# Stick-breaking attention layer with norms, gating, and input and output projections

A Trainium2 kernel in raw Bass, and a series of changes to it. Each change is traced through the code, then its result is given.

The kernel normalises x, projects it to q, k, v and a gate for eight pairs of heads, applies stick-breaking attention, and multiplies by the output weights before a final norm. Each float32 operand of a projection is held as a float32r high part and a low remainder, and `project` sums three matmul passes over them. Every pair runs in sixteen slots in which PE does scores, transposes and projections, ACT and DVE evacuate PSUM and split values, DVE runs the scan, and Pool forms products. Small buffers such as `stage`, `o_split`, `gate` and `newton` are reused throughout. Counting semaphores such as `qk_split`, `stage_ready`, `o_lo` and `out_ready` are the only order between engines.

## The inputs

The reference program's inputs, by name, type and shape:

~~~text
x: float32 [1, 1024, 1024]
norm_g: float32 [1, 1024]
sb_w_in: float32 [1, 1024, 4096]
sb_w_out: float32 [1, 1024, 1024]
hg_w_in: float32 [0, 1024, 4096]
hg_lb_logits: float32 [1, 1024]
hg_norm_g: float32 [0, 1024]
hg_w_out: float32 [0, 1024, 1024]
m2_w_in: float32 [0, 1024, 6176]
m2_conv_w: float32 [0, 4, 4096]
m2_conv_b: float32 [0, 4096]
m2_dt_bias: float32 [0, 32]
m2_a_log: float32 [0, 32]
m2_d: float32 [0, 32]
m2_norm_g: float32 [0, 2048]
m2_w_out: float32 [0, 2048, 1024]
ret_w_in: float32 [0, 1024, 6144]
ret_w_out: float32 [0, 2048, 1024]
final_g: float32 [1024]
~~~

## The kernel

This version passes the check below. Parts that the changes do not touch are left out, as marked.

~~~python
from contextlib import ExitStack
import concourse.bass as bass
from concourse import mybir
ALU = mybir.AluOpType
ACT = mybir.ActivationFunctionType
F32 = mybir.dt.float32
F32R = mybir.dt.float32r
U8 = mybir.dt.uint8
P = 128
D = 1024
S = 1024
HEADS = 16
HD = D // HEADS
PAIRS = HEADS // 2
KB = D // P
HALF = 512
GQ = HALF // P
SLOTS = 16
EPS = 1e-6
SCALE = HD ** -0.5
UNITS0 = 3
T_PER_PAIR, AV_PER_PAIR = 26, 24
# ... lines 23 to 36 left out
STEADY, LAST = plan(True), plan(False)
FIRST_SKIPS = 8
def t_base(p):
    if isinstance(p, int) and p == PAIRS:
        return t_base(PAIRS - 1) + T_PER_PAIR - 2
    return T_PER_PAIR * p + (2 - FIRST_SKIPS)
def av_base(p):
    return AV_PER_PAIR * p - FIRST_SKIPS
def is_last(p):
    return isinstance(p, int) and p == PAIRS - 1
def is_tail(p):
    return isinstance(p, int) and p == PAIRS
def is_first(p):
    return isinstance(p, int) and p == 0
def wait(eng, sem, value):
    if not isinstance(value, int) or value > 0:
        eng.wait_ge(sem, value)
def units_at(p, s):
    if isinstance(p, int) and (p == 0 and s < 4 or p == PAIRS and s >= 4):
        return []
    return (LAST if isinstance(p, int) and p >= PAIRS - 1 else STEADY)[s][1]
def av_at(p, s):
    if s > 0:
        return units_at(p, s - 1)
    return [] if is_first(p) else [(-1, -1, 1, 0, GQ - 1)]
def v_t_at(p, s):
    return None if isinstance(p, int) and p >= PAIRS - 1 else STEADY[s][0]
def proj_slots(p):
    return range(SLOTS // 2) if is_last(p) else range(SLOTS)
def proj_part(p, s):
    if is_last(p):
        return s // 4, 2 * (s % 4), 2 * (s % 4) + 1
    return (s % 4) // 2, 4 * (s % 2), 4 * (s % 2) + 3
def kind_of(p, s):
    return "g" if is_last(p) else "kvqg"[s // 4]
def evac_at(p, s):
    if s % 2 or is_tail(p) or (is_first(p) and s == 0):
        return None
    number = 2 * UNITS0 + 8 * p + s // 2 - 1
    if s == 0:
        return "g", 1, number
    if is_last(p):
        return ("g", s // 4 - 1, 2 * UNITS0 + 8 * p + s // 4 - 1) if s in (4, 8) else None
    return kind_of(p, s - 1), ((s - 1) % 4) // 2, number
def gate_at(p, s):
    evac = evac_at(p, s)
    if not evac or evac[0] != "g":
        return None
    return evac[1], 2 * p - 1 if s == 0 else 2 * p + evac[1]
PROLOGUE = (("k", 0), ("v", 0), ("k", 1), ("v", 1), ("q", 0), ("q", 1))
X_ACT = [(3, 0), (3, 1), (6, 0), (7, 0), (6, 1), (7, 1)]
X_DVE = [(0, 0), (1, 0), (2, 0), (0, 1), (1, 1), (2, 1), (4, 0), (5, 0), (4, 1), (5, 1)]
X_SCALED = {piece: (of, at + 1) for of, pieces in enumerate((X_DVE, X_ACT)) for at, piece in enumerate(pieces)}
XT_BEHIND = 3
WARM_UP = 34
BANKS = 5
LAST_TILE = 2 * KB - 1
PIECES = (slice(0, HALF // 2), slice(HALF // 2, HALF))
ACT_COLS = 344
def pieces_of(n):
    return PIECES if n == LAST_TILE else (slice(0, HALF),)
PARTIAL_TILES = 3
ORDER = [*range(PARTIAL_TILES, KB), *range(PARTIAL_TILES), *range(KB, 2 * KB)]
EARLY = [(n, b) for n in [*range(PARTIAL_TILES), *ORDER[:BANKS]] for b in range(PAIRS - 1)]
EARLY_BY_SLOT = {(PAIRS - 1, s): n for s, n in zip(range(8, 16), (7, 3, 2, 2, 4, 3, 4, 3))}
EARLY_BY_SLOT |= {(PAIRS, s): 4 for s in range(5)}
X_COUNT = [sum(ORDER[m] >= PARTIAL_TILES for m in range(at % 4, at + 1, 4)) for at in range(2 * KB)]
PARTIAL_SLOTS = (8, 11, 13)
WO_RING = 4
WO_BY_SLOT = {1: (0,), 2: (1,), 3: (2,), 4: (3,), 5: (4,), 6: (5,), 7: (6,), 9: (7,)}
LATE_LO = 8
WO_TAIL = {1: (8, 9), 2: (10,), 3: (11,), 4: (12, 13)}
WO_AFTER = (14, 15)
LATE_GATES = {1: 0, 10: 4, 11: 8}
def z_offset(i):
    return 2 * P if P * (i + 1) == HALF + P else 0
def stick_breaking_layer(nc, x, norm_g, w_in, w_out, final_g, out):
    o_hi_dram = nc.dram_tensor("o_hi_scratch", [PAIRS, P, S], F32).ap()
    o_lo_dram = nc.dram_tensor("o_lo_scratch", [PAIRS, P, S], F32).ap()
    with ExitStack() as ctx:
        def sb(name, shape, dt=F32):
            return ctx.enter_context(nc.sbuf_tensor(name, shape, dt))
        def ps(name, shape, dt=F32):
            return ctx.enter_context(nc.psum_tensor(name, shape, dt))
        def sem(name):
            return ctx.enter_context(nc.semaphore(name))
# ... lines 123 to 141 left out
        with nc.sbuf_tensor("w_split", [P, 2, 2, KB, P], F32R) as w_split:
# ... lines 143 to 147 left out
        def x_piece(b, part):
            return x_blocks[b][:, part * HALF:(part + 1) * HALF]
        def q_of(par, hh):
            return arena[:, par, 0, hh * S:(hh + 1) * S]
        def k_of(par, hh, swapped):
            return arena[:, par, 2 if swapped else 1, hh * S:(hh + 1) * S]
        def v_of(par):
            return arena[:, par, 3, :].rearrange("p (b x d) -> p b x d", b=KB, x=4)
        def w_out_of(half, hl):
            return arena[:, half, 2 * hl:2 * hl + 2, :].rearrange("p a (b n) -> p (a b) n", n=HALF)
# ... lines 158 to 224 left out
        def wait_wo(eng, n):
            eng.wait_ge(wo_loaded[n % WO_RING], 16 * (n // WO_RING + 1))
            eng.wait_ge(z_ready, SLOTS * (PAIRS - 1 + n // KB))
        def wait_values(eng, n):
            if n % KB >= KB // 2:
                eng.wait_ge(av_done, AV_PER_PAIR * (PAIRS - 1 + n // KB))
        def wo_lo_part(engine, n):
            engine.tensor_tensor(w_out_of(n // KB, 1)[:, n % KB, :], wo_raw[:, n % WO_RING, :],
                                 w_out_of(n // KB, 0)[:, n % KB, :].bitcast(F32), ALU.subtract
                                 ).then_inc(wo_ready, 1)
        def home_of(n):
            return w_raw[:, n, :] if n < 2 else stage[:, n - 2, :]
        def squares_of(n, piece):
            column = n if piece == 0 else KB
            return ssq[:, column:column + 1]
        y_half = a_g[1][:, :, :].rearrange("p a (b n) -> p (a b) n", b=2)
        def y_of(n):
            return y_half[:, n, :] if n < KB else gate[:, (n % 2) * HALF:(n % 2 + 1) * HALF]
        def out_of(b):
            return [stage[:, 0, :], stage[:, 1, :]] if b % 2 else [oT[:, 0:HALF], oT[:, HALF:S]]
        last_out = stage[:, :, :].rearrange("p a n -> p (a n)")
        def split_of(p, half):
            if is_tail(p):
                cols = slice(half * HALF, (half + 1) * HALF)
                return hT[:, 0, PAIRS - 1, cols], hT[:, 1, PAIRS - 1, cols]
            return o_split[:, 0, :], o_split[:, 1, :]
        def load_x_block(eng, b):
            eng.dma_start(x_blocks[b], x[b * P:(b + 1) * P, :]).then_inc(x_loaded[b], 16)
# ... lines 253 to 264 left out
        def _(sp):
# ... lines 266 to 289 left out
            def slot(p, par, s):
                if s % 4 < 2 and not (isinstance(p, int) and p >= PAIRS - 1):
                    m = s // 4
                    columns = p + (2 * KB + 1, 1, 3 * KB, KB + 2)[m]
                    load_w(2 * (UNITS0 + 1 + m) + 8 * p + s % 4, s % 4, s % 4, columns)
                if s in (3, 7) and not is_first(p) and not is_tail(p):
                    half = s // 4
                    sp.wait_ge(o_lo, 2 * p - 1 + half)
                    for dram, hl in ((o_hi_dram, 0), (o_lo_dram, 1)):
                        sp.dma_start(dram[bass.ds(p - 1, 1), :, half * HALF:(half + 1) * HALF]
                                     .rearrange("a p n -> (a p) n"),
                                     o_split[:, hl, :].bitcast(F32)).then_inc(o_stored, 16)
                if s == 5 and not (isinstance(p, int) and p >= PAIRS - 1):
                    swap_k(p + 1, 1 - par)
# ... lines 304 to 316 left out
            def load_wo(n):
                if n == 0:
                    sp.wait_ge(proj_done, 2 * UNITS0 + 8 * (PAIRS - 1))
                wait(sp, wo_ready, n - WO_RING + 1)
                sp.dma_start(wo_raw[:, n % WO_RING, :], wo_v[n % KB, :, (n // KB) * HALF:(n // KB + 1) * HALF]
                             ).then_inc(wo_loaded[n % WO_RING], 16)
            def load_o(half, b):
                cols = slice(half * HALF, (half + 1) * HALF)
                for dram, hl in ((o_hi_dram, 0), (o_lo_dram, 1)):
                    sp.dma_start(hT[:, hl, b, cols].bitcast(F32), dram[b, :, cols]).then_inc(o_loaded[half][b], 16)
            def load_xs(n):
                if n < 2:
                    sp.wait_ge(w_ready, 2 * UNITS0 + 2 + 8 * (PAIRS - 1))
                else:
                    sp.wait_ge(gate_ready, 2 * PAIRS - 3 + n)
                sp.dma_start(home_of(n), x[n * P:(n + 1) * P, 0:HALF]).then_inc(xs_loaded[n], 16)
            for n in range(WO_RING + 1):
                load_wo(n)
            slot(PAIRS - 1, 1, 3)
            load_wo(5)
            sp.wait_ge(proj_done, 2 * UNITS0 + 8 * (PAIRS - 1) + 1)
            sp.wait_ge(o_stored, 64 * (PAIRS - 2))
            for b in range(3):
                load_o(0, b)
            load_wo(6)
            for b in range(3, PAIRS - 2):
                load_o(0, b)
            sp.wait_ge(o_stored, 64 * (PAIRS - 2) + 32)
            load_o(0, PAIRS - 2)
            load_xs(0)
            load_wo(7)
            load_xs(1)
            slot(PAIRS - 1, 1, 7)
            sp.wait_ge(proj_done, 2 * UNITS0 + 8 * (PAIRS - 1) + 2)
            sp.wait_ge(o_stored, 64 * (PAIRS - 1))
            for b in range(PAIRS - 1):
                load_o(1, b)
                if b == 3:
                    load_xs(2)
            def load_x(n):
                wait(sp, y_sum, n - 3)
                if n == 0:
                    sp.wait_ge(t_done, t_base(PAIRS))
                if ORDER[n] < PARTIAL_TILES:
                    return
                b, nh = ORDER[n] % KB, ORDER[n] // KB
                sp.dma_start(a_g[0][:, n % 4, :], x[b * P:(b + 1) * P, nh * HALF:(nh + 1) * HALF]
                             ).then_inc(xr_loaded[n % 4], 16)
            for n in range(KB, KB + WO_RING):
                load_wo(n)
            sp.wait_ge(a_ready, SLOTS * PAIRS)
            sp.dma_start(rest[:, 1, 0:S], final_g.rearrange("(a n) -> a n", a=1).to_broadcast([P, S])
                         ).then_inc(fg_loaded, 16)
            for n in range(4):
                load_x(n)
            for n in range(KB + WO_RING, 2 * KB):
                load_wo(n)
            for n in range(4, 2 * KB):
                load_x(n)
            sp.wait_ge(out_ready, KB)
            sp.dma_start(out[S - P:S, ACT_COLS:S], last_out[:, ACT_COLS:S]).then_inc(stored[(KB - 1) % 2], 16)
        @block.tensor
        def _(pe):
            def project_pass(ring, bank, half, b, n):
                wl, hl = ((0, 0), (0, 1), (1, 0))[n]
                return nc.tensor.matmul(bank[:, :], w_split[:, ring, wl, b, :],
                                        hT[:, hl, b, half * HALF:(half + 1) * HALF],
                                        start=(b == 0 and n == 0), stop=(b == KB - 1 and n == 2))
            def project(ring, bank, half, b):
                for n in range(3):
                    mm = project_pass(ring, bank, half, b, n)
                return mm
            def transpose_v(t_index, t_bank, half_index, buf):
                pe.wait_ge(stage_ready, half_index + 1)
                wait(pe, t_lo, t_index - 1)
                for b in range(GQ):
                    last = nc.tensor.transpose(t_ps[t_bank][:, b * P:(b + 1) * P],
                                               stage[:, buf, b * P:(b + 1) * P], ident[:, :])
                last.then_inc(t_done, 1)
            def transpose_x(n):
                half, b = n // KB, n % KB
                wait(pe, xt_lo, n - 3)
                for i in range(4):
                    scaled, count = X_SCALED[4 * half + i, b // GQ]
                    pe.wait_ge((x_scaled, x_scaled_act)[scaled], count)
                    last = nc.tensor.transpose(z_banks[n % 4][:, i * P:(i + 1) * P],
                                               x_blocks[4 * half + i][:, b * P:(b + 1) * P], ident[:, :])
# ... lines 404 to 410 left out
            def project_first():
                for part in range(2):
                    pe.wait_ge(w_hi, part + 1)
                    for b in range(GQ * part, GQ * part + GQ):
                        pe.wait_ge(xt_hi, b + 1)
                        project_pass(0, proj_ps, 0, b, 0)
                        if b % GQ:
                            pe.wait_ge(xt_lo, b)
                            project_pass(0, proj_ps, 0, b - 1, 1)
                            if part == 0:
                                transpose_x(b + 3)
                    pe.wait_ge(xt_lo, GQ * part + GQ)
                    project_pass(0, proj_ps, 0, GQ * part + GQ - 1, 1)
                    if part == 0:
# ... lines 425 to 454 left out
            early = list(EARLY)
            def project_out(n, b, piece=0):
                nh, tokens = n // KB, slice((n % KB) * P, (n % KB + 1) * P)
                at = ORDER.index(n) + piece
# ... lines 459 to 464 left out
                if n in (0, GQ) and b < PAIRS - 1:
                    pe.wait_ge(o_loaded[n // GQ][b], 32)
                if n == ORDER[0] and b == PAIRS - 1:
                    pe.wait_ge(o_lo, 2 * PAIRS)
                if b == first:
                    if n == 0 and partial:
                        pe.wait_ge(stage_ready, 2 * UNITS0 + 8 * (PAIRS - 1) + 2)
                    elif partial or at == 0:
                        pe.wait_ge(partial_sum, n)
# ... lines 474 to 482 left out
                    mm.then_inc(partial_done, 1)
                return mm
            def scores(p, par, s):
                hh, i = s // 8, s % 8
                width = P * (i + 1)
                if s == 0:
                    pe.wait_ge(qk_split, 4 * p + 4)
                    pe.wait_ge(k_swapped, 64 * p + 64)
                    if is_first(p):
                        pe.wait_ge(xt_lo, 2 * KB)
                wait(pe, beta_ready, SLOTS * p + s - 1)
                z, q, first = z_ps[s % 2], q_of(par, hh)[:, i * P:(i + 1) * P], z_offset(i)
                for c in range(0, first + width, HALF):
                    c0, c1 = max(c, first), min(c + HALF, first + max(width, 2 * P))
                    for swapped in (False, True):
                        mm = nc.tensor.matmul(z[:, c0:c1], q, k_of(par, hh, swapped)[:, c0 - first:c1 - first],
                                              start=not swapped, stop=swapped)
                mm.then_inc(z_ready, 1)
            def project_part(p, s):
                half, b0, b1 = proj_part(p, s)
                unit = 0 if is_last(p) else s // 4
                if half == 0:
                    pe.wait_ge(w_ready, 2 * UNITS0 + 8 * p + 2 * unit + b0 // 4 + 1)
                if b0 == 0:
                    pe.wait_ge(stage_ready, 2 * UNITS0 + 8 * p + 2 * unit + half - (is_first(p) and s == 0))
                for b in range(b0, b1 + 1):
                    mm = project((UNITS0 + unit) % 2, proj_ps, half, b)
                if b1 == KB - 1:
                    mm.then_inc(proj_done, 1)
            def slot(p, par, s):
                q_late = is_first(p) and s == 0
                if q_late:
                    project_part(p, s)
                if not is_tail(p):
                    for block in {0: (s, s + 1), 1: ()}.get(s % 8, (s,)):
                        scores(p, par, block)
                if v_t_at(p, s) is not None:
                    t = v_t_at(p, s)
                    transpose_v(t_base(p) + t, t % 2, 2 * UNITS0 + 8 * p + 2 + (s == 8), int(s == 8))
                if not is_tail(p) and s in proj_slots(p) and not q_late:
                    project_part(p, s)
                if isinstance(p, int):
                    for _ in range(EARLY_BY_SLOT.get((p, s), 0)):
                        project_out(*early.pop(0))
                for t, av, ahh, grp, j in av_at(p, s):
                    apar = 1 - par if s < 5 else par
                    pe.wait_ge(t_lo, t_base(p) + t + 1)
                    if j == 0:
                        group = {1: -1, 5: 0, 9: 1, 13: 2}[s]
                        wait(pe, o_summed, 4 * p + group)
                    rel = max(0, j - GQ * grp)
                    for hl in range(2):
                        if rel == GQ - 1:
                            c, moving = HALF - 2 * P, aT_pad[:, hl, :]
                        else:
                            c = rel * P
                            moving = aT[:, av % 2, hl, c:HALF]
                        mm = nc.tensor.matmul(o_ps[:, c:HALF], v_of(apar)[:, j, 2 * ahh:2 * ahh + 2, :]
                                              .rearrange("p x d -> p (x d)"), moving,
                                              start=(j == 0 and hl == 0),
                                              stop=(j == GQ * (grp + 1) - 1 and hl == 1))
                    mm.then_inc(av_done, 1)
                for t, av, thh, grp, j in units_at(p, s):
                    wait(pe, t_lo, t_base(p) + t - 1)
                    if j == 0:
                        pe.wait_ge(a_ready, SLOTS * p + (0 if s < 4 else 4 * (s // 4)))
                    for i2 in range(max(0, j - GQ * grp), GQ):
                        last = nc.tensor.transpose(t_ps[t % 2][:, i2 * P:(i2 + 1) * P],
                                                   a_g[grp][:, i2, j * P:(j + 1) * P], ident[:, :])
                    last.then_inc(t_done, 1)
# ... lines 553 to 561 left out
        def _(act):
# ... lines 563 to 567 left out
            def root(cols, ready, count):
                act.wait_ge(ready, count)
                nc.scalar.activation(rstd[:, cols], ssq[:, cols], ACT.Abs_reciprocal_sqrt, scale=1.0 / D,
                                     bias=eps_col[:, :]).then_inc(root_ready, 1)
            nc.scalar.activation(newton[:, 0:1], eps_col[:, :], ACT.Abs_reciprocal_sqrt).then_inc(table_loaded, 1)
            def square_x(n, b):
                act.wait_ge(x_loaded[b], 16)
# ... lines 575 to 577 left out
            def hi_x(n):
                half, b = n // KB, n % KB
                act.wait_ge(xt_done, n + 1)
                nc.scalar.activation(hT[:, 0, b, half * HALF:(half + 1) * HALF], z_banks[n % 4][:, :],
                                     ACT.Copy, scale=g_col[:, b:b + 1]).then_inc(xt_hi, 1)
# ... lines 583 to 601 left out
            def v_hi(par, half, t_index, t_bank):
                act.wait_ge(t_done, t_index + 1)
                nc.scalar.activation(v_of(par)[:, GQ * half:GQ * half + GQ, 0:4:3, :],
                                     t_ps[t_bank][:, :].rearrange("p (b x d) -> p b x d", b=GQ, x=2),
                                     ACT.Copy).then_inc(t_hi, 1)
            def to_stage(bank, h, buf):
                act.wait_ge(proj_done, h + 1)
                nc.scalar.activation(stage[:, buf, :], bank[:, :], ACT.Copy).then_inc(stage_ready, 1)
            for h, (kind, half) in enumerate(PROLOGUE):
                if h in (2, 4):
                    act.wait_ge(qk_split, h // 2)
                if h in (3, 5):
                    act.wait_ge(t_done, h // 2)
                to_stage((proj_ps, o_ps)[h % 2], h, h % 2)
                if h == 0:
                    for n in range(KB, 2 * KB):
                        hi_x(n)
                if h in (3, 5):
                    v_hi(0, h // 2 - 1, h // 2 - 1, h // 2 - 1)
            def heads_hi(kind, par, half):
                cols = slice(half * HALF, (half + 1) * HALF)
                for hh in range(2):
                    rows = slice(HD * hh, HD * hh + HD)
                    to = q_of(par, hh) if kind == "q" else k_of(par, hh, False)
                    last = nc.scalar.activation(to[rows, cols], stage[rows, half, :], ACT.Copy)
                last.then_inc(qk_hi, 1)
            def split_hi_w(ring, part, unit):
                act.wait_ge(proj_done, 2 * unit - 2)
                act.wait_ge(w_loaded[part], 16 * unit + 16)
                nc.scalar.activation(w_split[:, ring, 0, 4 * part:4 * part + 4, :],
                                     w_raw[:, part, :].rearrange("p (b n) -> p b n", b=4), ACT.Copy
                                     ).then_inc(w_hi, 1)
            act.wait_ge(w_hi, 2 * UNITS0 + 2)
            def slot(p, par, s):
                evac = evac_at(p, s)
                if evac:
                    kind, half, h = evac
                    if kind == "g" and (s == 0 or not is_last(p)):
                        act.wait_ge(qk_split, 4 * p + (4 if s == 0 else 7 + half))
                    elif kind == "v":
                        act.wait_ge(qk_split, 4 * p + 5 + half)
                    elif kind == "q":
                        act.wait_ge(t_done, t_base(p) + STEADY[8 if half else 6][0] + 1)
                    elif is_first(p):
                        act.wait_ge(qk_split, 3 + half)
                    else:
                        act.wait_ge(gate_ready, 2 * p - 1 + half)
                    to_stage(proj_ps, h, half)
                    if kind in "kq":
                        act.wait_ge(stage_ready, h + 1)
                        heads_hi(kind, 1 - par, half)
                if gate_at(p, s):
                    half, number = gate_at(p, s)
                    act.wait_ge(stage_ready, evac[2] + 1)
                    wait(act, o_gated, number - 1)
                    nc.scalar.activation(gate[:, half * HALF:(half + 1) * HALF], stage[:, half, :],
                                         ACT.Sigmoid).then_inc(gate_sig, 1)
                if s % 4 == 1 and av_at(p, s - 1) and (not is_tail(p) or s < 9):
                    _, av, ohh, grp, _ = av_at(p, s - 1)[-1]
                    act.wait_ge(av_done, av_base(p) + av + 1)
                    if ohh == 0:
                        wait(act, o_lo, 2 * p - 1 + grp)
                    rows = slice(HD * ohh, HD * ohh + HD)
                    other = slice(HD - HD * ohh, 2 * HD - HD * ohh)
                    nc.scalar.activation(oT[rows, grp * HALF:(grp + 1) * HALF], o_ps[other, :],
                                         ACT.Copy).then_inc(o_shift, 1)
                for t, av, _, grp, j in (units_at(p, s - 1) if s else av_at(p, 0)):
                    rel = max(0, j - GQ * grp)
                    act.wait_ge(t_done, t_base(p) + t + 1)
                    wait(act, av_done, av_base(p) + av - 1)
                    to = aT_pad[:, 0, P:2 * P] if rel == GQ - 1 else aT[:, av % 2, 0, rel * P:HALF]
                    nc.scalar.activation(to, t_ps[t % 2][:, rel * P:HALF], ACT.Copy).then_inc(t_hi, 1)
                if s in (2, 6) and not is_first(p):
                    half = s // 4
                    act.wait_ge(o_gated, 2 * p - 1 + half)
                    if not is_tail(p):
                        wait(act, o_stored, 64 * (p - 1) + 32 * half)
                    nc.scalar.activation(split_of(p, half)[0], oT[:, half * HALF:(half + 1) * HALF],
                                         ACT.Copy).then_inc(o_hi, 1)
                if is_tail(p):
                    return
# ... lines 683 to 701 left out
            for at, n in enumerate(ORDER):
                for piece, cols in enumerate(pieces_of(n)):
                    act.wait_ge(y_sum, at + piece + 1)
                    wait(act, y_squared, at + piece)
                    nc.scalar.activation(rest[:, 0, cols], y_of(n)[:, cols], ACT.Square,
                                         accum_out=squares_of(n, piece)).then_inc(y_squared, 1)
                if n >= KB:
                    b = n - KB
                    act.wait_ge(y_squared, at + piece + 1)
                    act.wait_ge(base_ready, b + 1 + piece)
                    nc.scalar.activation(rstd[:, b:b + 1], squares_of(n, piece), ACT.Abs_reciprocal_sqrt, scale=1.0 / D,
                                         bias=mean_sq[:, b:b + 1]).then_inc(root_ready, 1)
                    act.wait_ge(y_weighted, 2 * b + 1)
                    if b < KB - 1:
# ... lines 716 to 718 left out
                        act.wait_ge(out_ready_act, b + 1)
                        act.dma_start(out[b * P:(b + 1) * P, 0:HALF], out_of(b)[0]).then_inc(stored[b % 2], 16)
                        act.wait_ge(out_ready, b + 1)
                        act.dma_start(out[b * P:(b + 1) * P, HALF:S], out_of(b)[1]).then_inc(stored[b % 2], 16)
                        continue
                    act.wait_ge(root_ready, 2 + KB)
# ... lines 725 to 727 left out
                    act.wait_ge(rstd_ready, 3 * (b + 2) + 2)
                    nc.scalar.activation(last_out[:, 0:ACT_COLS], last_out[:, 0:ACT_COLS], ACT.Copy,
                                         scale=newton[:, b:b + 1]).then_inc(out_ready_act, 1)
                    act.wait_ge(out_ready_act, KB)
                    act.dma_start(out[S - P:S, 0:ACT_COLS], last_out[:, 0:ACT_COLS]).then_inc(stored[b % 2], 16)
            for odd in range(2):
                act.wait_ge(stored[odd], 16 * KB)
        @block.vector
        def _(dve):
            def split_hi_w(ring, part):
                nc.vector.tensor_copy(w_split[:, ring, 0, 4 * part:4 * part + 4, :],
                                      w_raw[:, part, :].rearrange("p (b n) -> p b n", b=4)).then_inc(w_hi, 1)
            def rsqrt(cols, n):
                r, m, t = rstd[:, cols], mean_sq[:, cols], newton[:, cols]
                nc.vector.tensor_scalar(m, ssq[:, cols], 1.0 / D, EPS, ALU.mult, ALU.add).then_inc(mean_ready, 1)
                dve.wait_ge(root_ready, n + 1)
                dve.wait_ge(mean_ready, n + 1)
                nc.vector.tensor_tensor(t, r, r, ALU.mult).then_inc(rstd_ready, 1)
                dve.wait_ge(rstd_ready, 3 * n + 1)
                nc.vector.scalar_tensor_tensor(t, t, -0.5, m, ALU.mult, ALU.mult).then_inc(rstd_ready, 1)
                dve.wait_ge(rstd_ready, 3 * n + 2)
                nc.vector.scalar_tensor_tensor(r, t, 1.5, r, ALU.add, ALU.mult).then_inc(rstd_ready, 1)
                dve.wait_ge(rstd_ready, 3 * n + 3)
            nc.vector.memset(aT_pad[:, :, 0:P].bitcast(F32), 0.0)
# ... lines 752 to 758 left out
            def scale_x(pieces):
                for b, part in pieces:
                    nc.vector.tensor_scalar(x_piece(b, part), x_piece(b, part), rstd[:, b:b + 1], None,
                                            ALU.mult).then_inc(x_scaled, 1)
            def lo_x(n):
                half, b = n // KB, n % KB
# ... lines 765 to 769 left out
            def next_w(n):
                dve.wait_ge(w_loaded[n % 2], 16 * (n // 2 + 1))
                split_hi_w((n // 2) % 2, n % 2)
# ... lines 773 to 794 left out
            def heads_hi(kind, par, half, h, buf):
                dve.wait_ge(stage_ready, h + 1)
                cols = slice(half * HALF, (half + 1) * HALF)
                for hh in range(2):
                    rows = slice(HD * hh, HD * hh + HD)
                    to = q_of(par, hh) if kind == "q" else k_of(par, hh, False)
                    last = nc.vector.tensor_copy(to[rows, cols], stage[rows, buf, :])
                last.then_inc(qk_hi, 1)
            def heads_lo(kind, par, half, buf, count):
                dve.wait_ge(qk_hi, count)
                cols = slice(half * HALF, (half + 1) * HALF)
                for hh in range(2):
# ... lines 807 to 809 left out
                    last = nc.vector.tensor_tensor(to[other, cols], stage[rows, buf, :],
                                                   to[rows, cols].bitcast(F32), ALU.subtract)
                last.then_inc(qk_split, 1)
            def v_lo(par, half, t_index, t_bank):
                dve.wait_ge(t_hi, t_index + 1)
                blocks = slice(GQ * half, GQ * half + GQ)
                nc.vector.tensor_tensor(v_of(par)[:, blocks, 1:3, :],
                                        t_ps[t_bank][:, :].rearrange("p (b x d) -> p b x d", b=GQ, x=2),
                                        v_of(par)[:, blocks, 0:4:3, :].bitcast(F32), ALU.subtract
                                        ).then_inc(t_lo, 1)
# ... lines 820 to 834 left out
            def wo_hi_part(n):
                wait_wo(dve, n)
                nc.vector.tensor_copy(w_out_of(n // KB, 0)[:, n % KB, :], wo_raw[:, n % WO_RING, :]).then_inc(wo_hi, 1)
            def gate_product(half, number):
                dve.wait_ge(gate_sig, number + 1)
                cols = slice(half * HALF, (half + 1) * HALF)
                nc.vector.tensor_tensor(gate[:, cols], stage[:, half, :], gate[:, cols], ALU.mult
                                        ).then_inc(gate_ready, 1)
            def out_lo(p, half):
                dve.wait_ge(o_hi, 2 * p - 1 + half)
                hi, lo = split_of(p, half)
                nc.vector.tensor_tensor(lo, oT[:, half * HALF:(half + 1) * HALF], hi.bitcast(F32),
                                        ALU.subtract).then_inc(o_lo, 1)
            def heads_out(p, s):
                if s % 4 == 1 and av_at(p, s - 1) and (not is_tail(p) or s < 9):
                    _, _, ohh, grp, _ = av_at(p, s - 1)[-1]
                    group = {1: -1, 5: 0, 9: 1, 13: 2}[s]
                    dve.wait_ge(o_shift, 4 * p + group)
                    rows = slice(HD * ohh, HD * ohh + HD)
                    cols = slice(grp * HALF, (grp + 1) * HALF)
                    nc.vector.tensor_tensor(oT[rows, cols], o_ps[rows, :], oT[rows, cols], ALU.add
                                            ).then_inc(o_summed, 1)
                for t, av, _, grp, j in (units_at(p, s - 1) if s else av_at(p, 0)):
                    rel = max(0, j - GQ * grp)
                    dve.wait_ge(t_hi, t_base(p) + t + 1)
                    if rel == GQ - 1:
                        hi, lo = aT_pad[:, 0, P:2 * P], aT_pad[:, 1, P:2 * P]
                    else:
                        hi, lo = aT[:, av % 2, 0, rel * P:HALF], aT[:, av % 2, 1, rel * P:HALF]
                    nc.vector.tensor_tensor(lo, t_ps[t % 2][:, rel * P:HALF], hi.bitcast(F32), ALU.subtract
                                            ).then_inc(t_lo, 1)
            def slot(p, par, s):
                if is_last(p):
                    heads_out(p, s)
                evac = evac_at(p, s)
                if evac:
                    kind, half, h = evac
                    if kind in "kq":
                        heads_lo(kind, 1 - par, half, half, 4 * p + 5 + half + (2 if kind == "q" else 0))
                if gate_at(p, s) and not is_last(p):
                    gate_product(*gate_at(p, s))
                if not is_last(p):
                    heads_out(p, s)
                if s in (2, 6) and not is_first(p) and not (is_last(p) and s == 6):
                    out_lo(p, s // 4)
                if is_tail(p):
                    for n in WO_TAIL.get(s, ()):
                        wo_hi_part(n)
                    return
                width = P * (s % 8 + 1)
                span = rest[:, s % 2, S - 1:(S - 1 - width if width < S else None):-1]
                if is_first(p) and s == 0:
                    dve.wait_ge(restart_ready, 1)
                dve.wait_ge(rest_ready, SLOTS * p + s + 1)
                nc.vector.tensor_tensor_scan(span, span, restart[:, S - 1:(S - 1 - width if width < S else None):-1],
                                             0.0, ALU.mult, ALU.max).then_inc(scan_done, 1)
                if v_t_at(p, s) is not None:
                    t = v_t_at(p, s)
                    v_lo(1 - par, s // 8, t_base(p) + t, t % 2)
                if is_last(p) and s == LATE_LO:
                    out_lo(p, 1)
                if is_last(p) and s in LATE_GATES:
                    gate_product(*gate_at(p, LATE_GATES[s]))
                if is_last(p):
                    for n in WO_BY_SLOT.get(s, ()):
                        dve.wait_ge(wo_hi, n + 1)
                        wait_values(dve, n)
                        wo_lo_part(nc.vector, n)
                if is_last(p) and s in PARTIAL_SLOTS:
                    n = PARTIAL_SLOTS.index(s)
                    dve.wait_ge(partial_done, n + 1)
                    dve.wait_ge(xs_loaded[n], 16)
                    nc.vector.tensor_tensor(home_of(n), proj_ps[:, :], home_of(n), ALU.add
                                            ).then_inc(partial_sum, 1)
            over_pairs(dve, slot)
            def weigh(b, half, cols=slice(0, HALF), whole=True):
                mm = nc.vector.tensor_tensor(out_of(b)[half][:, cols], y_of(b + KB * half)[:, cols],
                                             rest[:, 1, half * HALF + cols.start:half * HALF + cols.stop], ALU.mult)
                if whole:
                    mm.then_inc(y_weighted, 1)
            for at, n in enumerate(ORDER):
# ... lines 916 to 918 left out
                if n >= KB:
                    if b == 0:
                        dve.wait_ge(fg_loaded, 16)
                    wait(dve, stored[b % 2], 32 * (b // 2))
                    dve.wait_ge(y_sum, at)
                    weigh(b, 0)
# ... lines 925 to 934 left out
                for piece, cols in enumerate(pieces_of(n)):
                    dve.wait_ge(y_done, at + piece + 1)
                    nc.vector.tensor_tensor(y_of(n)[:, cols], y_banks[(at + piece) % BANKS][:, cols],
                                            addend[:, cols], ALU.add).then_inc(y_sum, 1)
                    if n < KB:
                        continue
                    dve.wait_ge(y_sum, at + piece + 1)
                    weigh(b, 1, cols, piece + 1 == len(pieces_of(n)))
                    if n == LAST_TILE and piece == 0:
# ... lines 944 to 950 left out
                r, t, total = rstd[:, b:b + 1], newton[:, b:b + 1], ssq[:, b:b + 1]
                dve.wait_ge(y_squared, at + piece + 1)
                dve.wait_ge(base_ready, b + 1 + piece)
                nc.vector.scalar_tensor_tensor(total, squares_of(n, piece), 1.0 / D, mean_sq[:, b:b + 1],
                                               ALU.mult, ALU.add).then_inc(total_ready, 1)
                done = 3 * (b + 2)
                dve.wait_ge(root_ready, 2 + b + 1)
                dve.wait_ge(total_ready, b + 1)
                nc.vector.scalar_tensor_tensor(t, r, r, total, ALU.mult, ALU.mult).then_inc(rstd_ready, 1)
                dve.wait_ge(rstd_ready, done + 1)
                nc.vector.tensor_scalar(t, t, -0.5, 1.5, ALU.mult, ALU.add).then_inc(rstd_ready, 1)
                dve.wait_ge(rstd_ready, done + 2)
                dve.wait_ge(y_weighted, 2 * b + 2)
                if n == LAST_TILE:
                    nc.vector.tensor_scalar(last_out[:, ACT_COLS:S], last_out[:, ACT_COLS:S], r, t,
                                            ALU.mult, ALU.mult).then_inc(out_ready, 1)
                    continue
                nc.vector.tensor_tensor(r, r, t, ALU.mult).then_inc(rstd_ready, 1)
                dve.wait_ge(rstd_ready, done + 3)
                nc.vector.tensor_scalar(out_of(b)[1], out_of(b)[1], r, None, ALU.mult).then_inc(out_ready, 1)
        @block.gpsimd
        def _(pool):
            pool.dma_start(g_col[:, :], norm_g).then_inc(g_loaded, 16)
            nc.gpsimd.memset(ident[:, :], 0.0).then_inc(zeros_ready, 1)
            pool.wait_ge(zeros_ready, 1)
            nc.gpsimd.affine_select(out=ident[:, :], in_=ident[:, :], compare_op=ALU.not_equal, fill=1.0, base=0,
                                    pattern=[[-1, P]], channel_multiplier=1).then_inc(consts_ready, 1)
            nc.gpsimd.memset(restart[:, 0:S - P], 0)
            pool.wait_ge(consts_ready, 2)
            nc.gpsimd.tensor_copy(restart[:, S - P:S], ident[:, :]).then_inc(restart_ready, 1)
            def lo_w(n, ring, part):
                pool.wait_ge(w_hi, n + 1)
                to = w_split[:, ring, :, 4 * part:4 * part + 4, :]
                nc.gpsimd.tensor_tensor(to[:, 1], w_raw[:, part, :].rearrange("p (b n) -> p b n", b=4),
                                        to[:, 0].bitcast(F32), ALU.subtract).then_inc(w_ready, 1)
            for n in range(2 * UNITS0 + 2):
                if n == 0:
                    pool.wait_ge(x_scaled, 6)
                lo_w(n, (n // 2) % 2, n % 2)
            def wo_lo_late(n):
                pool.wait_ge(wo_hi, n + 1)
                wait_values(pool, n)
                wo_lo_part(nc.gpsimd, n)
            def slot(p, par, s):
                if s in (1, 5) and not is_first(p):
                    half = s // 4
                    pool.wait_ge(o_summed, 4 * p - 1 + half)
                    pool.wait_ge(gate_ready, 2 * p - 1 + half)
                    cols = slice(half * HALF, (half + 1) * HALF)
                    nc.gpsimd.tensor_tensor(oT[:, cols], oT[:, cols], gate[:, cols], ALU.mult
                                            ).then_inc(o_gated, 1)
                if is_tail(p):
                    for n in WO_TAIL.get(s, ()):
                        if n < KB + KB // 2:
                            wo_lo_late(n)
                    return
                i = s % 8
                width = P * (i + 1)
                a = a_g[i // GQ][:, i % GQ, 0:width]
                if is_first(p) and s == 0:
                    pool.wait_ge(consts_ready, 2)
                pool.wait_ge(beta_ready, SLOTS * p + s + 1)
                pool.wait_ge(scan_done, SLOTS * p + s + 1)
                nc.gpsimd.tensor_tensor(a, a, rest[:, s % 2, S + 1 - width:S + 1], ALU.mult
                                        ).then_inc(a_ready, 1)
                if s % 2 and not is_last(p):
                    part = s % 4 // 2
                    lo_w(2 * (UNITS0 + 4 * p + s // 4 + 1) + part, (UNITS0 + 1 + s // 4) % 2, part)
            over_pairs(pool, slot)
            for n in range(KB + KB // 2, 2 * KB):
                wo_lo_late(n)
def kernel(**inputs):
# ... lines 1023 to 1035 left out
    aps = {name: nc.dram_tensor(name, a.shape, F32, kind="ExternalInput").ap() for name, a in arrays.items()}
    out = nc.dram_tensor("out", [S, D], F32, kind="ExternalOutput").ap()
# ... lines 1038 to 1041 left out
~~~

## The check

Each version is built for the chip and then run in the instruction-level simulator with its race detector on. The run must end, and the outputs must be finite and agree with the reference within bounds. A version can fail by a data race (a PSUM bank conflict among them), a semaphore race, a deadlock, NaN or inf, wrong values, a read of memory that it has not written, or a refusal by the build. The simulator fills memory that was never written with NaN and refuses most reads of bytes that still belong to an earlier tile.

## Change 1, to the kernel above

~~~diff
--- before.py
+++ after.py
@@ -93,6 +93,7 @@
 LAST_TILE = 2 * KB - 1
 PIECES = (slice(0, HALF // 2), slice(HALF // 2, HALF))
 ACT_COLS = 344
+LAST_PIECES = (slice(ACT_COLS, 684), slice(684, S))
 def pieces_of(n):
     return PIECES if n == LAST_TILE else (slice(0, HALF),)
 PARTIAL_TILES = 3
@@ -373,8 +374,9 @@
                 load_wo(n)
             for n in range(4, 2 * KB):
                 load_x(n)
-            sp.wait_ge(out_ready, KB)
-            sp.dma_start(out[S - P:S, ACT_COLS:S], last_out[:, ACT_COLS:S]).then_inc(stored[(KB - 1) % 2], 16)
+            for piece, cols in enumerate(LAST_PIECES):
+                sp.wait_ge(out_ready, KB + piece)
+                sp.dma_start(out[S - P:S, cols], last_out[:, cols]).then_inc(stored[(KB - 1) % 2], 16)
         @block.tensor
         def _(pe):
             def project_pass(ring, bank, half, b, n):
@@ -486,10 +488,12 @@
                 hh, i = s // 8, s % 8
                 width = P * (i + 1)
                 if s == 0:
-                    pe.wait_ge(qk_split, 4 * p + 4)
+                    pe.wait_ge(qk_split, 4 * p + (3 if is_first(p) else 4))
                     pe.wait_ge(k_swapped, 64 * p + 64)
                     if is_first(p):
                         pe.wait_ge(xt_lo, 2 * KB)
+                if is_first(p) and s == GQ:
+                    pe.wait_ge(qk_split, 4)
                 wait(pe, beta_ready, SLOTS * p + s - 1)
                 z, q, first = z_ps[s % 2], q_of(par, hh)[:, i * P:(i + 1) * P], z_offset(i)
                 for c in range(0, first + width, HALF):
@@ -510,16 +514,13 @@
                 if b1 == KB - 1:
                     mm.then_inc(proj_done, 1)
             def slot(p, par, s):
-                q_late = is_first(p) and s == 0
-                if q_late:
-                    project_part(p, s)
                 if not is_tail(p):
                     for block in {0: (s, s + 1), 1: ()}.get(s % 8, (s,)):
                         scores(p, par, block)
                 if v_t_at(p, s) is not None:
                     t = v_t_at(p, s)
                     transpose_v(t_base(p) + t, t % 2, 2 * UNITS0 + 8 * p + 2 + (s == 8), int(s == 8))
-                if not is_tail(p) and s in proj_slots(p) and not q_late:
+                if not is_tail(p) and s in proj_slots(p):
                     project_part(p, s)
                 if isinstance(p, int):
                     for _ in range(EARLY_BY_SLOT.get((p, s), 0)):
@@ -616,6 +617,8 @@
                 if h == 0:
                     for n in range(KB, 2 * KB):
                         hi_x(n)
+                if h == 2:
+                    nc.scalar.activation(newton[:, 0:1], eps_col[:, :], ACT.Sigmoid)
                 if h in (3, 5):
                     v_hi(0, h // 2 - 1, h // 2 - 1, h // 2 - 1)
             def heads_hi(kind, par, half):
@@ -731,7 +734,7 @@
                     act.wait_ge(out_ready_act, KB)
                     act.dma_start(out[S - P:S, 0:ACT_COLS], last_out[:, 0:ACT_COLS]).then_inc(stored[b % 2], 16)
             for odd in range(2):
-                act.wait_ge(stored[odd], 16 * KB)
+                act.wait_ge(stored[odd], 16 * (KB + odd))
         @block.vector
         def _(dve):
             def split_hi_w(ring, part):
@@ -962,8 +965,9 @@
                 dve.wait_ge(rstd_ready, done + 2)
                 dve.wait_ge(y_weighted, 2 * b + 2)
                 if n == LAST_TILE:
-                    nc.vector.tensor_scalar(last_out[:, ACT_COLS:S], last_out[:, ACT_COLS:S], r, t,
-                                            ALU.mult, ALU.mult).then_inc(out_ready, 1)
+                    for cols in LAST_PIECES:
+                        nc.vector.tensor_scalar(last_out[:, cols], last_out[:, cols], r, t,
+                                                ALU.mult, ALU.mult).then_inc(out_ready, 1)
                     continue
                 nc.vector.tensor_tensor(r, r, t, ALU.mult).then_inc(rstd_ready, 1)
                 dve.wait_ge(rstd_ready, done + 3)
~~~

The change splits the last output store in two, lets the first `scores` start at `qk_split` 3, moves slot 0's `project_part` after the scores, and adds a Sigmoid into `newton`. Two things are to be checked: whether ACT's first in-slot increment of `qk_hi` is ordered after DVE's last prologue increment, and whether `stored[1]` reaches exactly `16 * (KB + 1)`.

`scores` for the first pair now waits `pe.wait_ge(qk_split, 4 * p + (3 if is_first(p) else 4))`, which is 3. PE then runs `project_part` for slots 0 and 1, waiting on `w_ready` 7 and 8 and `stage_ready` 5, and raises `proj_done` to 7. ACT's slot 2 evacuation (k, half 0) waits `act.wait_ge(qk_split, 3 + half)`, again 3, then `proj_done` 7 and `stage_ready` 7, and `heads_hi` adds to `qk_hi`.

The prologue splits four k and q halves, and in-slot counts start at 5, so the first four `qk_hi` adds are DVE's. The fourth `heads_lo` waits for `qk_hi` 4 and then makes `qk_split` 4. Nothing on ACT's path needs that 4. ACT's add may land before DVE's wait has passed, so three DVE adds plus ACT's one can meet it, and `heads_lo` can read a high part not yet written.

`stored[1]` gets 96 from blocks 1, 3 and 5, 16 from ACT and 32 from SP. That is 144 = 16 × 9, as awaited. The fault is the unordered `qk_hi` add.

Verdict: it fails with a semaphore race.

Result: the version failed with a semaphore race.

~~~text
SemaphoreRace: Activation (I-3416) increments semaphore 126:qk_hi from 4 to 5 and is not ordered after DVE (I-4926)'s wait for it >= 4, which can be met by DVE (I-4924) (incremented it to 4) and also by this update: on hardware the wait may pass after either.
~~~

## Change 2, to the kernel above

~~~diff
--- before.py
+++ after.py
@@ -93,6 +93,7 @@
 LAST_TILE = 2 * KB - 1
 PIECES = (slice(0, HALF // 2), slice(HALF // 2, HALF))
 ACT_COLS = 344
+LAST_PIECES = (slice(ACT_COLS, 684), slice(684, S))
 def pieces_of(n):
     return PIECES if n == LAST_TILE else (slice(0, HALF),)
 PARTIAL_TILES = 3
@@ -486,10 +487,12 @@
                 hh, i = s // 8, s % 8
                 width = P * (i + 1)
                 if s == 0:
-                    pe.wait_ge(qk_split, 4 * p + 4)
+                    pe.wait_ge(qk_split, 4 * p + (3 if is_first(p) else 4))
                     pe.wait_ge(k_swapped, 64 * p + 64)
                     if is_first(p):
                         pe.wait_ge(xt_lo, 2 * KB)
+                if is_first(p) and s == GQ:
+                    pe.wait_ge(qk_split, 4)
                 wait(pe, beta_ready, SLOTS * p + s - 1)
                 z, q, first = z_ps[s % 2], q_of(par, hh)[:, i * P:(i + 1) * P], z_offset(i)
                 for c in range(0, first + width, HALF):
@@ -510,16 +513,13 @@
                 if b1 == KB - 1:
                     mm.then_inc(proj_done, 1)
             def slot(p, par, s):
-                q_late = is_first(p) and s == 0
-                if q_late:
-                    project_part(p, s)
                 if not is_tail(p):
                     for block in {0: (s, s + 1), 1: ()}.get(s % 8, (s,)):
                         scores(p, par, block)
                 if v_t_at(p, s) is not None:
                     t = v_t_at(p, s)
                     transpose_v(t_base(p) + t, t % 2, 2 * UNITS0 + 8 * p + 2 + (s == 8), int(s == 8))
-                if not is_tail(p) and s in proj_slots(p) and not q_late:
+                if not is_tail(p) and s in proj_slots(p):
                     project_part(p, s)
                 if isinstance(p, int):
                     for _ in range(EARLY_BY_SLOT.get((p, s), 0)):
@@ -616,6 +616,8 @@
                 if h == 0:
                     for n in range(KB, 2 * KB):
                         hi_x(n)
+                if h == 2:
+                    nc.scalar.activation(newton[:, 0:1], eps_col[:, :], ACT.Sigmoid)
                 if h in (3, 5):
                     v_hi(0, h // 2 - 1, h // 2 - 1, h // 2 - 1)
             def heads_hi(kind, par, half):
@@ -643,7 +645,7 @@
                     elif kind == "q":
                         act.wait_ge(t_done, t_base(p) + STEADY[8 if half else 6][0] + 1)
                     elif is_first(p):
-                        act.wait_ge(qk_split, 3 + half)
+                        act.wait_ge(qk_split, 4)
                     else:
                         act.wait_ge(gate_ready, 2 * p - 1 + half)
                     to_stage(proj_ps, h, half)
@@ -731,7 +733,7 @@
                     act.wait_ge(out_ready_act, KB)
                     act.dma_start(out[S - P:S, 0:ACT_COLS], last_out[:, 0:ACT_COLS]).then_inc(stored[b % 2], 16)
             for odd in range(2):
-                act.wait_ge(stored[odd], 16 * KB)
+                act.wait_ge(stored[odd], 16 * (KB + odd))
         @block.vector
         def _(dve):
             def split_hi_w(ring, part):
@@ -962,8 +964,9 @@
                 dve.wait_ge(rstd_ready, done + 2)
                 dve.wait_ge(y_weighted, 2 * b + 2)
                 if n == LAST_TILE:
-                    nc.vector.tensor_scalar(last_out[:, ACT_COLS:S], last_out[:, ACT_COLS:S], r, t,
-                                            ALU.mult, ALU.mult).then_inc(out_ready, 1)
+                    for cols in LAST_PIECES:
+                        nc.vector.tensor_scalar(last_out[:, cols], last_out[:, cols], r, t,
+                                                ALU.mult, ALU.mult).then_inc(out_ready, 1)
                     continue
                 nc.vector.tensor_tensor(r, r, t, ALU.mult).then_inc(rstd_ready, 1)
                 dve.wait_ge(rstd_ready, done + 3)
~~~

The change has DVE finish `last_out` in two pieces, raises the final `stored` wait, reorders the first pair's `scores` and `project_part`, and adds an early Sigmoid. Two things are to be checked: whether SP's store of `last_out` is ordered after every piece and brings `stored[1]` to the awaited count, and whether `scores` reads q's second half only after `qk_split` 4.

DVE now finishes `last_out` with two instructions, columns 344 to 684 and 684 to 1024, each with `.then_inc(out_ready, 1)`. Blocks 0 to 6 add seven, so the first piece makes 8 and the second 9. SP's lines are unchanged: `sp.wait_ge(out_ready, KB)` waits for 8, then one DMA reads `last_out[:, ACT_COLS:S]`. The first piece alone meets that wait, while the DMA also reads columns 684 to 1023, which the second piece writes in place. `last_out` is a view of `stage`, so this is an unordered read of `stage`, and unscaled values can be stored.

The count is a second fault. `stored[1]` gets 96 + 16 + 16 = 128, and ACT awaits 16 × 9 = 144. That would show only once every engine is idle; SP's DMA issues earlier, so the data race is met first.

In `scores`, blocks 0 to 3 read q columns below 512. At `s == GQ` PE waits `qk_split` 4 before the columns from 512 on, so that place holds.

Verdict: it fails with a data race.

Result: the version failed with a data race.

~~~text
RaceCondition: Single-core race (core 0)
READ(stage) without proper synchronization with prior op WRITE(stage) which is DVE instruction #625, but this READ is only synchronized with DVE instructions through #624. The current op is SDMA packets on HWDGE queue of SP (qSPDynamicHW) engines 0,1,2,3,4,5,6,7,8,9,10,11,12,13,14,15 (#188 on engine 0).
Prior Instruction I-5860 : DVE TensorScalarPtr out=[dt.float32@stage_set+684:[[1024, 128], [1, 340]]] in=[dt.float32@stage_set+684:[[1024, 128], [1, 340]], dt.float32@rstd_set+7:[[8, 128], [1, 1]], dt.float32@newton_set+7:[[8, 128], [1, 1]]] op0=AluOpType.mult reverse0=False op1=AluOpType.mult reverse1=False apply_transpose=False is_tensor_scalar_addr=False is_scalar_tensor_tensor=False is_tensor_tensor_scan=False negate_second_output=False  update:S[out_ready]++1
[cut]
~~~

## Change 3, to the kernel above

~~~diff
--- before.py
+++ after.py
@@ -616,6 +616,8 @@
                 if h == 0:
                     for n in range(KB, 2 * KB):
                         hi_x(n)
+                if h == 2:
+                    nc.scalar.activation(newton[:, 0:1], eps_col[:, :], ACT.Sigmoid)
                 if h in (3, 5):
                     v_hi(0, h // 2 - 1, h // 2 - 1, h // 2 - 1)
             def heads_hi(kind, par, half):
@@ -643,7 +645,7 @@
                     elif kind == "q":
                         act.wait_ge(t_done, t_base(p) + STEADY[8 if half else 6][0] + 1)
                     elif is_first(p):
-                        act.wait_ge(qk_split, 3 + half)
+                        act.wait_ge(qk_split, 4)
                     else:
                         act.wait_ge(gate_ready, 2 * p - 1 + half)
                     to_stage(proj_ps, h, half)
~~~

The change adds a Sigmoid from `eps_col` into `newton[:, 0:1]` in ACT's prologue and makes the first pair's k evacuations both wait for `qk_split` 4. Two things are to be checked: whether DVE's fourth `qk_split` increment needs nothing that ACT issues after that wait, and whether the Sigmoid's write is ordered against every DVE access to `newton[:, 0:1]`.

The first pair's k evacuations are in ACT's slots 2 and 4. Half 1 already waited for 3 + 1 = 4; only half 0 rises from 3. Its next step, `to_stage`, waits `proj_done` 7, which PE raises in slot 1, behind `scores` with `pe.wait_ge(qk_split, 4 * p + 4)`. ACT therefore already depended on the fourth increment there. That `heads_lo` needs `qk_hi` 4 and the q half that ACT's prologue stages as `stage_ready` 6, issued before any slot. No cycle arises.

The Sigmoid follows `to_stage` at h = 2, which waits `proj_done` 3. `rsqrt` uses the same columns of `newton` and `rstd` and ends with `dve.wait_ge(rstd_ready, 3 * n + 3)`, before DVE's `scale_x` reads `rstd`. Projections consume transposes that wait on `x_scaled`, so these accesses are over.

DVE next touches `newton[:, 0:1]` in the final loop, as a write after `root_ready` 3. ACT adds that from a later instruction, and the Trainium skill's "PSUM — Partial Sum Buffer" calls ScalarE's queue strict FIFO. Nothing reads the Sigmoid's value, and both writes stay ordered.

Verdict: it passes the check.

Result: the version passed the check.

## Change 4, to the kernel above

~~~diff
--- before.py
+++ after.py
@@ -875,8 +875,12 @@
                     gate_product(*gate_at(p, s))
                 if not is_last(p):
                     heads_out(p, s)
-                if s in (2, 6) and not is_first(p) and not (is_last(p) and s == 6):
-                    out_lo(p, s // 4)
+                if s in (2, 6) and not is_first(p):
+                    half = s // 4
+                    dve.wait_ge(o_hi, 2 * p - 1 + half)
+                    hi, lo = split_of(p, half)
+                    nc.vector.tensor_tensor(lo, oT[:, half * HALF:(half + 1) * HALF], hi.bitcast(F32),
+                                            ALU.subtract).then_inc(o_lo, 1)
                 if is_tail(p):
                     for n in WO_TAIL.get(s, ()):
                         wo_hi_part(n)
@@ -891,8 +895,6 @@
                 if v_t_at(p, s) is not None:
                     t = v_t_at(p, s)
                     v_lo(1 - par, s // 8, t_base(p) + t, t % 2)
-                if is_last(p) and s == LATE_LO:
-                    out_lo(p, 1)
                 if is_last(p) and s in LATE_GATES:
                     gate_product(*gate_at(p, LATE_GATES[s]))
                 if is_last(p):
@@ -984,8 +986,6 @@
                 nc.gpsimd.tensor_tensor(to[:, 1], w_raw[:, part, :].rearrange("p (b n) -> p b n", b=4),
                                         to[:, 0].bitcast(F32), ALU.subtract).then_inc(w_ready, 1)
             for n in range(2 * UNITS0 + 2):
-                if n == 0:
-                    pool.wait_ge(x_scaled, 6)
                 lo_w(n, (n // 2) % 2, n % 2)
             def wo_lo_late(n):
                 pool.wait_ge(wo_hi, n + 1)
~~~

The change writes the `out_lo` steps inline, moves the last pair's second one from slot 8 to slot 6, and drops Pool's `x_scaled` wait before the first `lo_w`. Two things are to be checked: whether `o_hi` reaches `2 * p` without needing DVE work after that point in slot 6, and whether `w_hi` alone orders everything the first `lo_w` reads and writes.

`o_hi` rises once per half from pair 1 on, so the last pair's second half is 14. ACT adds it in slot 6 after `o_gated` 14 and `o_stored` 64 × 6 + 32 = 416. Pool's slot 5 product needs `o_summed` 28 and `gate_ready` 14. DVE supplies these in slot 5's `heads_out` and, through `LATE_GATES`, in slot 1. The 416 includes SP's slot 3 stores, which wait `o_lo` 13 from DVE's slot 2; `load_wo(4)` ahead of them needs `wo_ready` 1 from slot 1.

In slot 6 the last pair's `heads_out` runs at the top of `slot`, so its `t_lo` adds precede the new wait. No later DVE line is needed. After 416 the half 0 stores have read `o_split`, so it may be overwritten.

The first `lo_w` reads `w_raw[:, 0, :]` and the high part in `w_split`, and writes the low part. `next_w(0)` waits `w_loaded[0]` 16, and its copy adds `w_hi` 1, so that count covers both load and copy. `x_scaled` counts writes to x pieces, which `lo_w` never touches. Both places hold.

Verdict: it passes the check.

Result: the version passed the check.

## Change 5, on top of change 3

~~~diff
--- before.py
+++ after.py
@@ -93,6 +93,7 @@
 LAST_TILE = 2 * KB - 1
 PIECES = (slice(0, HALF // 2), slice(HALF // 2, HALF))
 ACT_COLS = 344
+LAST_PIECES = (slice(ACT_COLS, 684), slice(684, S))
 def pieces_of(n):
     return PIECES if n == LAST_TILE else (slice(0, HALF),)
 PARTIAL_TILES = 3
@@ -104,10 +105,11 @@
 PARTIAL_SLOTS = (8, 11, 13)
 WO_RING = 4
 WO_BY_SLOT = {1: (0,), 2: (1,), 3: (2,), 4: (3,), 5: (4,), 6: (5,), 7: (6,), 9: (7,)}
-LATE_LO = 8
+LATE_PRODUCT, LATE_HI, LATE_LO = 8, 9, 10
+LATE_SIGMOID = 10
 WO_TAIL = {1: (8, 9), 2: (10,), 3: (11,), 4: (12, 13)}
 WO_AFTER = (14, 15)
-LATE_GATES = {1: 0, 10: 4, 11: 8}
+LATE_GATES = {1: 0, 10: 4, 12: 8}
 def z_offset(i):
     return 2 * P if P * (i + 1) == HALF + P else 0
 def stick_breaking_layer(nc, x, norm_g, w_in, w_out, final_g, out):
@@ -346,13 +348,12 @@
             load_xs(0)
             load_wo(7)
             load_xs(1)
+            load_xs(2)
             slot(PAIRS - 1, 1, 7)
             sp.wait_ge(proj_done, 2 * UNITS0 + 8 * (PAIRS - 1) + 2)
             sp.wait_ge(o_stored, 64 * (PAIRS - 1))
             for b in range(PAIRS - 1):
                 load_o(1, b)
-                if b == 3:
-                    load_xs(2)
             def load_x(n):
                 wait(sp, y_sum, n - 3)
                 if n == 0:
@@ -373,8 +374,9 @@
                 load_wo(n)
             for n in range(4, 2 * KB):
                 load_x(n)
-            sp.wait_ge(out_ready, KB)
-            sp.dma_start(out[S - P:S, ACT_COLS:S], last_out[:, ACT_COLS:S]).then_inc(stored[(KB - 1) % 2], 16)
+            for piece, cols in enumerate(LAST_PIECES):
+                sp.wait_ge(out_ready, KB + piece)
+                sp.dma_start(out[S - P:S, cols], last_out[:, cols]).then_inc(stored[(KB - 1) % 2], 16)
         @block.tensor
         def _(pe):
             def project_pass(ring, bank, half, b, n):
@@ -486,10 +488,12 @@
                 hh, i = s // 8, s % 8
                 width = P * (i + 1)
                 if s == 0:
-                    pe.wait_ge(qk_split, 4 * p + 4)
+                    pe.wait_ge(qk_split, 4 * p + (3 if is_first(p) else 4))
                     pe.wait_ge(k_swapped, 64 * p + 64)
                     if is_first(p):
                         pe.wait_ge(xt_lo, 2 * KB)
+                if is_first(p) and s == GQ:
+                    pe.wait_ge(qk_split, 4)
                 wait(pe, beta_ready, SLOTS * p + s - 1)
                 z, q, first = z_ps[s % 2], q_of(par, hh)[:, i * P:(i + 1) * P], z_offset(i)
                 for c in range(0, first + width, HALF):
@@ -510,16 +514,13 @@
                 if b1 == KB - 1:
                     mm.then_inc(proj_done, 1)
             def slot(p, par, s):
-                q_late = is_first(p) and s == 0
-                if q_late:
-                    project_part(p, s)
                 if not is_tail(p):
                     for block in {0: (s, s + 1), 1: ()}.get(s % 8, (s,)):
                         scores(p, par, block)
                 if v_t_at(p, s) is not None:
                     t = v_t_at(p, s)
                     transpose_v(t_base(p) + t, t % 2, 2 * UNITS0 + 8 * p + 2 + (s == 8), int(s == 8))
-                if not is_tail(p) and s in proj_slots(p) and not q_late:
+                if not is_tail(p) and s in proj_slots(p):
                     project_part(p, s)
                 if isinstance(p, int):
                     for _ in range(EARLY_BY_SLOT.get((p, s), 0)):
@@ -652,9 +653,10 @@
                     if kind in "kq":
                         act.wait_ge(stage_ready, h + 1)
                         heads_hi(kind, 1 - par, half)
-                if gate_at(p, s):
-                    half, number = gate_at(p, s)
-                    act.wait_ge(stage_ready, evac[2] + 1)
+                gate_slot = {8: None, LATE_SIGMOID: 8}.get(s, s) if is_last(p) else s
+                if gate_slot is not None and gate_at(p, gate_slot):
+                    half, number = gate_at(p, gate_slot)
+                    act.wait_ge(stage_ready, evac_at(p, gate_slot)[2] + 1)
                     wait(act, o_gated, number - 1)
                     nc.scalar.activation(gate[:, half * HALF:(half + 1) * HALF], stage[:, half, :],
                                          ACT.Sigmoid).then_inc(gate_sig, 1)
@@ -673,8 +675,8 @@
                     wait(act, av_done, av_base(p) + av - 1)
                     to = aT_pad[:, 0, P:2 * P] if rel == GQ - 1 else aT[:, av % 2, 0, rel * P:HALF]
                     nc.scalar.activation(to, t_ps[t % 2][:, rel * P:HALF], ACT.Copy).then_inc(t_hi, 1)
-                if s in (2, 6) and not is_first(p):
-                    half = s // 4
+                if s in (2, LATE_HI if is_last(p) else 6) and not is_first(p):
+                    half = int(s > 2)
                     act.wait_ge(o_gated, 2 * p - 1 + half)
                     if not is_tail(p):
                         wait(act, o_stored, 64 * (p - 1) + 32 * half)
@@ -993,14 +995,15 @@
                 pool.wait_ge(wo_hi, n + 1)
                 wait_values(pool, n)
                 wo_lo_part(nc.gpsimd, n)
+            def out_product(p, half):
+                pool.wait_ge(o_summed, 4 * p - 1 + half)
+                pool.wait_ge(gate_ready, 2 * p - 1 + half)
+                cols = slice(half * HALF, (half + 1) * HALF)
+                nc.gpsimd.tensor_tensor(oT[:, cols], oT[:, cols], gate[:, cols], ALU.mult
+                                        ).then_inc(o_gated, 1)
             def slot(p, par, s):
-                if s in (1, 5) and not is_first(p):
-                    half = s // 4
-                    pool.wait_ge(o_summed, 4 * p - 1 + half)
-                    pool.wait_ge(gate_ready, 2 * p - 1 + half)
-                    cols = slice(half * HALF, (half + 1) * HALF)
-                    nc.gpsimd.tensor_tensor(oT[:, cols], oT[:, cols], gate[:, cols], ALU.mult
-                                            ).then_inc(o_gated, 1)
+                if s in (1, 5) and not is_first(p) and not (is_last(p) and s == 5):
+                    out_product(p, s // 4)
                 if is_tail(p):
                     for n in WO_TAIL.get(s, ()):
                         if n < KB + KB // 2:
@@ -1015,6 +1018,8 @@
                 pool.wait_ge(scan_done, SLOTS * p + s + 1)
                 nc.gpsimd.tensor_tensor(a, a, rest[:, s % 2, S + 1 - width:S + 1], ALU.mult
                                         ).then_inc(a_ready, 1)
+                if is_last(p) and s == LATE_PRODUCT:
+                    out_product(p, 1)
                 if s % 2 and not is_last(p):
                     part = s % 4 // 2
                     lo_w(2 * (UNITS0 + 4 * p + s // 4 + 1) + part, (UNITS0 + 1 + s // 4) % 2, part)
~~~

The change delays the last pair's second output product, split and gate, moves `load_xs(2)` ahead of SP's slot 7 store, splits the final store and reorders the first scores. Two things are to be checked: whether the waits of `load_xs(2)`, `out_product` and `out_lo` form no cycle, and whether slot 10's Sigmoid overwrites `gate` only after `out_product` has read it.

`load_xs(2)` waits `gate_ready` 2 × 8 − 3 + 2 = 15, which DVE adds in slot 10, behind that slot's `out_lo(p, 1)`. `out_lo` needs `o_hi` 14 from ACT's slot 9, which needs `o_gated` 14 from Pool's slot 8 and `o_stored` 416 from SP's slot 3 stores, issued before `load_xs(2)`. Pool needs `gate_ready` 14 from DVE's slot 1. That chain has no cycle. Slot 10's Sigmoid has number 15 and waits `o_gated` 14, the add `out_product` makes once it has read `gate`, so it is ordered.

The end decides. SP now loops over `LAST_PIECES` and waits `out_ready` 8, then 9. DVE still issues one `tensor_scalar` over `last_out[:, ACT_COLS:S]` with one add. Blocks 0 to 6 add seven, so the total is 8.

The first store goes out; the second waits for a ninth add, and DVE has no instruction left to make it. ACT's final `16 * KB` is met by 96 + 16 + 16 = 128, a count that would ignore a third store, but SP parks first. SP never finishes, so the run cannot end.

Verdict: it deadlocks.

Result: the version deadlocked.

~~~text
DeadlockException: Deadlock detected!
simulate(): machine quiescent with 5 timeline(s) still parked — deadlock:
  The program has branches, so an instruction said to be still to come may never run.
  Core 0: SP is stuck at I-479 (DMACopy, kernel.py:379): out_ready (Sem183) is 8 and must be >= 9. Everything found on this core that adds to it has run; DVE I-5861 (TensorScalarPtr, kernel.py:969) is the last in program order.
  Core 0: PL is stuck at I-6350 (EventSemaphore, just after kernel.py:234): barrier_Pool_Activation_PE_DVE_SP_gather (Sem96) is 3 and must be >= 4. SP I-6347 (Drain, just after kernel.py:379) would add 1, but comes 2 instructions after I-479, where SP is stuck.
[cut]
~~~

## Change 6, on top of change 3

~~~diff
--- before.py
+++ after.py
@@ -93,6 +93,7 @@
 LAST_TILE = 2 * KB - 1
 PIECES = (slice(0, HALF // 2), slice(HALF // 2, HALF))
 ACT_COLS = 344
+LAST_PIECES = (slice(ACT_COLS, 684), slice(684, S))
 def pieces_of(n):
     return PIECES if n == LAST_TILE else (slice(0, HALF),)
 PARTIAL_TILES = 3
@@ -373,8 +374,9 @@
                 load_wo(n)
             for n in range(4, 2 * KB):
                 load_x(n)
-            sp.wait_ge(out_ready, KB)
-            sp.dma_start(out[S - P:S, ACT_COLS:S], last_out[:, ACT_COLS:S]).then_inc(stored[(KB - 1) % 2], 16)
+            for piece, cols in enumerate(LAST_PIECES):
+                sp.wait_ge(out_ready, KB + piece)
+                sp.dma_start(out[S - P:S, cols], last_out[:, cols]).then_inc(stored[(KB - 1) % 2], 16)
         @block.tensor
         def _(pe):
             def project_pass(ring, bank, half, b, n):
@@ -486,7 +488,7 @@
                 hh, i = s // 8, s % 8
                 width = P * (i + 1)
                 if s == 0:
-                    pe.wait_ge(qk_split, 4 * p + 4)
+                    pe.wait_ge(qk_split, 4 * p + (3 if is_first(p) else 4))
                     pe.wait_ge(k_swapped, 64 * p + 64)
                     if is_first(p):
                         pe.wait_ge(xt_lo, 2 * KB)
@@ -510,16 +512,13 @@
                 if b1 == KB - 1:
                     mm.then_inc(proj_done, 1)
             def slot(p, par, s):
-                q_late = is_first(p) and s == 0
-                if q_late:
-                    project_part(p, s)
                 if not is_tail(p):
                     for block in {0: (s, s + 1), 1: ()}.get(s % 8, (s,)):
                         scores(p, par, block)
                 if v_t_at(p, s) is not None:
                     t = v_t_at(p, s)
                     transpose_v(t_base(p) + t, t % 2, 2 * UNITS0 + 8 * p + 2 + (s == 8), int(s == 8))
-                if not is_tail(p) and s in proj_slots(p) and not q_late:
+                if not is_tail(p) and s in proj_slots(p):
                     project_part(p, s)
                 if isinstance(p, int):
                     for _ in range(EARLY_BY_SLOT.get((p, s), 0)):
@@ -733,7 +732,7 @@
                     act.wait_ge(out_ready_act, KB)
                     act.dma_start(out[S - P:S, 0:ACT_COLS], last_out[:, 0:ACT_COLS]).then_inc(stored[b % 2], 16)
             for odd in range(2):
-                act.wait_ge(stored[odd], 16 * KB)
+                act.wait_ge(stored[odd], 16 * (KB + odd))
         @block.vector
         def _(dve):
             def split_hi_w(ring, part):
@@ -964,8 +963,9 @@
                 dve.wait_ge(rstd_ready, done + 2)
                 dve.wait_ge(y_weighted, 2 * b + 2)
                 if n == LAST_TILE:
-                    nc.vector.tensor_scalar(last_out[:, ACT_COLS:S], last_out[:, ACT_COLS:S], r, t,
-                                            ALU.mult, ALU.mult).then_inc(out_ready, 1)
+                    for cols in LAST_PIECES:
+                        nc.vector.tensor_scalar(last_out[:, cols], last_out[:, cols], r, t,
+                                                ALU.mult, ALU.mult).then_inc(out_ready, 1)
                     continue
                 nc.vector.tensor_tensor(r, r, t, ALU.mult).then_inc(rstd_ready, 1)
                 dve.wait_ge(rstd_ready, done + 3)
~~~

The change lets the first pair's `scores` start at `qk_split` 3, moves slot 0's `project_part` after them, and finishes and stores the last output in two pieces. Two things are to be checked: whether `scores` from slot 4 on is ordered after the fourth `qk_split` increment through its remaining waits, and whether `out_ready` and `stored[1]` reach exactly the counts awaited.

`scores` blocks 0 to 3 read q columns below 512, which the third `qk_split` increment completes. Blocks 4 to 7 read columns from 512, and `scores` itself no longer waits for 4. PE reaches block 4 only in slot 4, after slot 2's `project_part`. There `proj_part` gives half 1 and b0 = 0, so PE waits `stage_ready` 6 + 1 = 7.

The prologue makes six `stage_ready` adds. The seventh is ACT's slot 2 `to_stage`, which stands behind `act.wait_ge(qk_split, 4)` in the version it starts from. So `qk_split` 4 precedes `stage_ready` 7, which precedes block 4. The same ACT wait puts its first in-slot `qk_hi` add behind DVE's wait for `qk_hi` 4.

DVE adds `out_ready` seven times for blocks 0 to 6 and once for each of two pieces, 9 in all; SP waits 8 for columns 344 to 684 and 9 for 684 to 1024. `stored[1]` gets 96 from blocks 1, 3 and 5, 16 from ACT and 32 from SP: 144 = 16 × 9. `stored[0]` gets 128 = 16 × 8. Every awaited count is met exactly.

Verdict: it passes the check.

Result: the version passed the check.
